# A change to a kernel

A Trainium2 kernel in Tile. Each change is traced through the code before it is run; then its result is given, and at the end why.

## The inputs

From the reference program:

~~~python
D_MODEL = 1024
BATCH = 1
SEQ = 512
DEPTH = 2
N_GROUPS = 4
HEADS = 4
HEAD_DIM = 64
D_GROUP = HEADS * HEAD_DIM
D_MIX = N_GROUPS * D_GROUP
D_FF = 2816
Q_BLOCK = 128
ROPE_THETA = 10000.0
MLA_Q_RANK = 256
MLA_KV_RANK = 128
MLA_D_NOPE = 64
MLA_D_ROPE = 32
MLA_D_V = 64
NSA_CMP_LEN = 32
NSA_CMP_STRIDE = 16
NSA_SEL_LEN = 64
NSA_N_SEL = 8
NSA_N_INIT = 1
NSA_N_LOCAL = 2
NSA_WINDOW = 512
DSA_TOPK = 256
DSA_IDX_HEADS = 8
DSA_IDX_DIM = 32
DN_ALPHA = (2.0 * DEPTH) ** 0.25
DN_BETA = (8.0 * DEPTH) ** -0.25
LN_EPS = 1e-5
RMS_EPS = 1e-6
NEG_INF = -1e30
FORCE_SCORE = 1e4
D_IN = sum(w for _, w in IN_SPLITS)
DEPTH_2 = 1
SSM_EXPAND = 2
SSM_D_INNER = SSM_EXPAND * D_MODEL
SSM_HEAD_DIM = 64
SSM_HEADS = SSM_D_INNER // SSM_HEAD_DIM
SSM_GROUPS = 4
SSM_HEADS_PER_GROUP = SSM_HEADS // SSM_GROUPS
SSM_D_STATE = 128
SSM_CONV = 4
SSM_CHUNK = 128
SSM_BC_DIM = SSM_GROUPS * SSM_D_STATE
SSM_CONV_DIM = SSM_D_INNER + 2 * SSM_BC_DIM
SSM_NORM_GROUP = SSM_D_INNER // SSM_GROUPS
def setup_inputs(seed=0):
    out = dict(first_inputs(seed))
    for name, value in second_inputs(seed + 1).items():
        if name != "x":
            out[name + "_2"] = value
    return out
def setup_inputs(seed=0):
    import zlib
    import numpy as np
    out = dict(_drawn_inputs(seed))
    spreads = {}
    factors = {'mla_q_norm': 6.572,
     'mla_kv_norm': 4.177,
     'group_norm_g': 2.876,
     'ssm_conv_b_2': 4.273,
     'lru_b_r_2': 29.215,
     'lru_b_i_2': 8.0,
     'ssm_norm_w_2': 2.695,
     'lru_conv_b_2': 3.137}
    for name, (base, spread) in spreads.items():
        noise = np.random.default_rng([zlib.crc32(name.encode()), seed]).standard_normal(out[name].shape)
        drawn = base * np.exp(spread * noise) if base else spread * noise
        out[name] = jnp.asarray(drawn.astype(out[name].dtype))
    for name, factor in factors.items():
        out[name] = (out[name] * factor).astype(out[name].dtype)
    return out
~~~

## The kernel

This version passes the check below. Parts that the changes do not touch are left out, as marked.

~~~python
from collections import deque
from contextlib import ExitStack
import numpy as np
import concourse.bass as bass
import concourse.tile as tile
from concourse import mybir
F32 = mybir.dt.float32
F32R = mybir.dt.float32r
BF = mybir.dt.bfloat16
I32 = mybir.dt.int32
AF = mybir.ActivationFunctionType
OP = mybir.AluOpType
AX = mybir.AxisListType
P = 128
S = 512
NT = 4
KD = 8
# ... lines 18 to 24 stand in the diff
_VECS = {}
_NV = [0]
def _vec(name, n):
    _VECS[name] = _NV[0]
    _NV[0] += n
for _l in range(2):
    for _n in ("ln1_g", "ln1_b", "ln2_g", "ln2_b", "ln3_g", "ln3_b", "group_norm_g"):
# ... lines 32 to 35 left out
for _n, _w in (("norm1_w", 8), ("norm2_w", 8), ("norm_f_w", 8), ("b_gate", 16), ("cw", 96), ("cb", 24),
# ... lines 37 to 47 left out
TOK_GROUPS = (("dsa", 1324, 1748), ("dsaq", 1068, 1324), ("mla", 0, 416), ("nsaq", 416, 736), ("nsak", 736, 1068),
              ("sbv", 2260, 2516))
def _col_blocks(w):
    k, c = w.shape
    return w.reshape(k // P, P, c // P, P).transpose(2, 1, 0, 3).reshape(c // P, P, k)
# ... lines 53 to 58 stand in the diff
    f = np.float32
    p = np.arange(P)[:, None]
    j = np.arange(P)[None, :]
    t = np.arange(S).astype(f)
    out = {
        "ident": p == j, "tri": p <= j, "ntri": -(p >= j).astype(f),
        "causal": np.where(j > p, f(NEG), f(0)), "strict": np.where(j <= p, f(NEG), f(0)),
        "ssd": np.where(j < p, f(NEG), f(0)),
    }
    tok = np.arange(NT)[None, :, None] * P + np.arange(P)[:, None, None]
    ok = (16 * np.arange(31) + 31)[None, None, :] <= tok
    out["cmpneg"] = np.where(ok, f(0), f(NEG)).reshape(P, 124)
    out["cmpok"] = ok.reshape(P, 124)
    for d in (64, 32):
        inv = f(10000.0) ** (-np.arange(0, d, 2, dtype=f) / f(d))
        ang = t[:, None] * inv[None, :]
        c, s = np.cos(ang).astype(f), np.sin(ang).astype(f)
        for n, a in ((f"c{d}", np.concatenate([c, c], 1)), (f"s{d}", np.concatenate([-s, s], 1))):
            out[n] = a.reshape(NT, P, d).transpose(1, 0, 2).reshape(P, NT * d)
    return np.concatenate([np.asarray(out[n], f) for n in _CST], axis=1)
def _pair_selectors():
    sel = np.zeros((64, 16, 2, 64), np.float32)
# ... lines 81 to 84 left out
    return sel.reshape(64, 16 * P)
def _layouts(a):
    o = {}
    o["x"] = a["x"][0].T.reshape(KD, P, S).transpose(1, 0, 2)
    ffn_in, ffn_out, grp = [], [], {n: [] for n, _, _ in TOK_GROUPS}
    sbqk, uq, ukv, wc1, wc2, wout = [], [], [], [], [], []
    vec = np.zeros((P, NVEC), np.float32)
    def put(name, v):
# ... lines 93 to 99 stand in the diff
            grp[n].append(_row_blocks(w[:, c0:c1]))
        sbqk.append(_col_blocks(w[:, 1748:2260]))
        uq.append(_row_blocks(a["mla_w_uq"][l]))
        ukv.append(a["mla_w_ukv"][l])
        c1 = [a[f"nsa_cmp_{n}1"][l].reshape(32, 64, 64).transpose(1, 0, 2).reshape(64, 2048) for n in ("wk", "wv")]
        wc1.append(np.concatenate(c1, 0))
        k2, v2 = a["nsa_cmp_wk2"][l], a["nsa_cmp_wv2"][l]
        wc2.append(np.concatenate([np.concatenate([k2, k2], 1), np.concatenate([v2, v2], 1)], 0))
        wout.append(_col_blocks(a["w_out"][l]))
        for n in ("ln1_g", "ln1_b", "ln2_g", "ln2_b", "ln3_g", "ln3_b", "group_norm_g", "mla_q_norm", "mla_kv_norm"):
# ... lines 110 to 116 stand in the diff
        o["g_" + n] = np.stack(grp[n])
    o["sbqk"], o["uq"], o["ukv"], o["wc1"], o["wc2"] = map(np.stack, (sbqk, uq, ukv, wc1, wc2))
    o["wout"] = np.stack(wout)
    w = a["w_in_2"][0]
    o["w_gate"] = _col_blocks(w[:, :2048])
    o["w_z"] = _col_blocks(w[:, 2048:4096])
    o["w_xbc"] = _col_blocks(w[:, 4096:7168])
    o["w_dt"] = _row_blocks(w[:, 7168:7200])
    o["w_lx"] = _col_blocks(w[:, 7200:8480])
    o["w_ly"] = _col_blocks(w[:, 8480:9760])
    o["w_ri"] = np.concatenate([a["lru_w_r_2"][0], a["lru_w_i_2"][0]], 2)
    o["w_ossm"] = _col_blocks(a["w_out_ssm_2"][0])
    o["w_olru"] = _col_blocks(a["w_out_lru_2"][0])
    o["w_o2"] = _col_blocks(a["w_out_2"][0])
    for n in ("norm1_w", "norm2_w", "ssm_norm_w"):
        put(n, _cols(a[n + "_2"][0]))
    put("norm_f_w", _cols(a["norm_f_w_2"]))
    put("b_gate", _cols(a["b_branch_gate_2"][0]))
    put("cw", a["ssm_conv_w_2"][0].reshape(4, 24, P).transpose(2, 1, 0).reshape(P, 96))
    put("cb", _cols(a["ssm_conv_b_2"][0]))
    put("ssm_d", _cols(np.repeat(a["ssm_d_2"][0], 64)))
    put("lw", a["lru_conv_w_2"][0].reshape(4, 10, P).transpose(2, 1, 0).reshape(P, 40))
# ... lines 139 to 142 left out
    put("dt_bias", np.broadcast_to(a["ssm_dt_bias_2"][0][None], (P, 32)))
    put("a_log", np.broadcast_to(a["ssm_a_log_2"][0][None], (P, 32)))
# ... lines 145 to 147 left out
    return {n: np.ascontiguousarray(v) for n, v in o.items()}
class Slot:
    def __init__(self, ap, free, i):
        self.ap_, self.free, self.i = ap, free, i
# ... lines 152 to 159 left out
class Engine:
    def __init__(self, engine):
        self.engine = engine
# ... lines 163 to 168 left out
class Core:
    def __init__(self, nc):
        for n in ("tensor", "vector", "scalar", "gpsimd", "sync"):
            setattr(self, n, Engine(getattr(nc, n)))
def interleave(streams):
    done = [0] * len(streams)
    live = set(range(len(streams)))
    def when(j):
        _, units, start, end = streams[j]
# ... lines 178 to 185 left out
class Outcome:
    def __init__(self, net, g, b):
        self.net = net
        nc = net.nc
        g, b = net.v(g, 0, KD), net.v(b, 0, KD)
        self.cols = net.small("fcol")
        self.gains, self.consts = net.small("fgain"), net.small("fcon")
        self.g2, self.gb = self.cols[:, :KD], self.cols[:, KD:2 * KD]
        g1 = self.cols[:, 2 * KD:3 * KD]
        nc.vector.tensor_tensor(g1, g, g, op=OP.mult)
        nc.vector.tensor_reduce(self.gains[:, 0:1], g1, op=OP.add, axis=AX.X)
        nc.vector.tensor_scalar(self.g2, g1, 2.0, None, op0=OP.mult)
        nc.vector.scalar_tensor_tensor(self.gb, g, 2.0, b, op0=OP.mult, op1=OP.mult)
        nc.vector.tensor_reduce(self.gains[:, 1:2], self.gb, op=OP.add, axis=AX.X)
        nc.vector.tensor_tensor(g1, b, b, op=OP.mult)
        nc.vector.tensor_reduce(self.gains[:, 2:3], g1, op=OP.add, axis=AX.X)
        p = net.ps("fcp")
        nc.tensor.matmul(p[:, :3], net.mean, self.gains[:, :3], start=True, stop=True)
        nc.vector.tensor_scalar(self.consts[:, :3], p[:, :3], 0.5, None, op0=OP.mult)
        self.last = self.consts[:, 4:8].rearrange("p (o k) -> p o k", o=2)
        nc.vector.tensor_scalar(self.last, self.cols[:, :2 * KD].rearrange("p (o k) -> p o k", o=2)[:, :, KD - 2:],
                                1.0 / 1024, None, op0=OP.mult)
        self.g = g
        self.totals = [net.running(n) for n in ("fq", "fg", "fb")]
    def take(self, x, k, c):
        net = self.net
# ... lines 212 to 214 left out
        if k >= KD - 2:
            for t in range(c.start, c.stop, P):
                i = t // P
                mm(self.sums[:, i:i + 1], sq[:, t:t + P], net.part, start=False, stop=True, skip_group_check=True)
                mm(self.sums[:, 4 + i:12 + i:4], x[:, t:t + P], self.last[:, :, k - KD + 2], start=False, stop=True, skip_group_check=True)
            return
        net.add_in(self.totals[0], sq, c)
        for total, gain in zip(self.totals[1:], (self.g2, self.gb)):
            t = net.begin(total)
            if total[1]:
                net.nc.vector.scalar_tensor_tensor(t, x, gain[:, k:k + 1], t, op0=OP.mult, op1=OP.add)
            else:
                net.nc.vector.tensor_scalar(t, x, gain[:, k:k + 1], None, op0=OP.mult)
                total[1].add(0)
        if k == KD - 3:
            self.sums = net.ps("fsums")
            for o, total in enumerate(self.totals):
                for t in range(NT):
                    mm(self.sums[:, 4 * o + t:4 * o + t + 1], total[0][:, t * P:(t + 1) * P], net.part, start=o + t == 0,
                       stop=True, skip_group_check=True)
            self.totals.clear()
    def norm(self, mu, r, c):
        net, tt, stt = self.net, self.net.nc.vector.tensor_tensor, self.net.nc.vector.scalar_tensor_tensor
        n = mu.shape[1]
        q, a, b = (self.sums[:, o + c.start // P:o + c.start // P + n] for o in (0, 4, 8))
        st = net.small("fst")
        v, t = st[:, :n], st[:, 4:4 + n]
        stt(v, mu, self.consts[:, 0:1], a, op0=OP.mult, op1=OP.add)
        tt(v, v, mu, op=OP.mult)
        tt(v, v, q, op=OP.add)
        tt(v, v, r, op=OP.mult)
        stt(t, mu, self.consts[:, 1:2], b, op0=OP.mult, op1=OP.add)
        tt(v, v, t, op=OP.add)
        tt(v, v, r, op=OP.mult)
        net.nc.vector.tensor_scalar(v, v, self.consts[:, 2:3], 1e-6, op0=OP.add, op1=OP.add)
        self.st, self.r = st, net.rsqrt(st, 0, 16, 32, n)
    def spread(self):
# ... lines 252 to 257 stand in the diff
        self.lower = self.nc.vector
        self.cp = ctx.enter_context(tc.tile_pool(name="cp", bufs=1))
        self.ar = ctx.enter_context(tc.tile_pool(name="ar", bufs=1))
        self.wp = ctx.enter_context(tc.tile_pool(name="wp", bufs=1))
        self.sp = ctx.enter_context(tc.tile_pool(name="sp", bufs=1))
        self.pp = ctx.enter_context(tc.tile_pool(name="pp", bufs=1, space=bass.MemoryType.PSUM))
        self.dp = ctx.enter_context(tc.tile_pool(name="dp", bufs=1, space=bass.MemoryType.DRAM))
        self.slots = deque(range(NSLOT))
        self.banks = deque(range(4))
        self.gbanks = deque(range(4, 8))
        self.smalls = deque(range(28))
    def a(self, name, dt=F32):
        i = self.slots.popleft()
        return Slot(self.ar.tile([P, S], dt, name=name, tag=f"s{i}", bufs=1), self.slots, i)
    def ps(self, name):
        i = self.banks.popleft()
        return Slot(self.pp.tile([P, S], F32, name=name, tag=f"b{i}", bufs=1), self.banks, i)
    def pg(self, name):
        i = self.gbanks.popleft()
        return Slot(self.pp.tile([P, S], F32, name=name, tag=f"b{i}", bufs=1), self.gbanks, i)
    def join_banks(self):
        assert len(self.gbanks) == 4
        self.banks.extend(self.gbanks)
        self.gbanks = self.banks
    def part_banks(self):
        assert len(self.banks) == 8
        self.gbanks = deque(self.banks.popleft() for _ in range(4))
    def small(self, name):
        i = self.smalls.popleft()
        return Slot(self.sp.tile([P, 48], F32, name=name, tag=f"m{i}", bufs=1), self.smalls, i)
    def use_tables(self, name):
        with self.tc.issue_after(self.last.ins):
            self.nc.scalar.preload_act_table_set(name)
    def setup(self):
# ... lines 292 to 296 left out
        c = {n: self.cst[:, o:o + w] for n, (o, w) in _CST.items()}
# ... lines 298 to 307 left out
    def setup_later(self):
        nc, c = self.nc, self.c
        with self.tc.issue_after(self.low.ins):
            self.bf = self.cp.tile([P, 4, P], BF, name="bfc")
            for i, n in enumerate(("ident", "causal", "strict", "ssd")):
# ... lines 313 to 317 left out
            nc.vector.tensor_scalar(self.hv, self.vec[:, _VECS["cw"]:_VECS["cw"] + 120], 0.5, None, op0=OP.mult)
            self.ey = self.cp.tile([64, 32], F32R, name="ey")
            nc.vector.tensor_tensor(self.ey, self.ident[:64, :32], self.ident[:64, 32:64], op=OP.add)
    def v(self, name, i=0, n=1):
# ... lines 322 to 328 stand in the diff
        nc = self.nc
        raw = self.wload(src, n)
        hi = self.wp.tile([P, WCH], F32R, name="whi", tag="whi", bufs=4)
        lo = self.wp.tile([P, WCH], F32R, name="wlo", tag="wlo", bufs=4)
# ... lines 333 to 343 stand in the diff
        h, l = self.a(name + "h", F32R), self.a(name + "l", F32R)
        nc.scalar.activation(h, ps, AF.Copy, scale=scale)
        nc.vector.scalar_tensor_tensor(l, ps, scale, h.bitcast(F32), op0=OP.mult, op1=OP.subtract)
        return h, l
    def mm3(self, out, l, r, first, last):
        mm = self.nc.tensor.matmul
        mm(out, l[0], r[0], start=first, stop=False)
        mm(out, l[0], r[1], start=False, stop=False)
        mm(out, l[1], r[0], start=False, stop=last)
    def gemm(self, src, xs, name, m=P):
        out = self.pg(name)
        k, n = 0, len(xs)
        per = min(n, WCH // m)
        parts = -(-n // per)
        per = -(-n // parts)
        while k < n:
            c = min(per, n - k)
            w = self.wchunk(src[:, k * m:(k + c) * m], c * m)
            for i in range(c):
                self.mm3(out[:m], [q[:, i * m:(i + 1) * m] for q in w], xs[k + i], k + i == 0, k + i == n - 1)
            k += c
        return out
    def blocks(self, srcs, xs, name, tail):
        n = len(srcs)
        for m in range(n - tail):
            yield m, ALL, self.gemm(srcs[m], xs, name)
        ws = [(self.kept if m < n - 1 else self.wchunks)(srcs[m], len(xs)) for m in range(n - tail, n)]
        for half in HALVES:
            for i, w in list(enumerate(ws))[::1 if half.start == 0 else -1]:
                out = self.pg(name)
                for k, x in enumerate(xs):
                    self.mm3(out[:, half], w[k], [q[:, half] for q in x], k == 0, k == len(xs) - 1)
                yield n - tail + i, half, out
                del out
    def gemm_head(self, srcs, xs, name, ws=None):
        ws = ws or [self.wchunks(s, len(xs)) for s in srcs]
        outs = [self.pg(name) for _ in srcs]
        for half in HALVES:
            for k, x in enumerate(xs):
                for out, w in zip(outs, ws):
                    self.mm3(out[:, half], w[k], [q[:, half] for q in x], k == 0, k == len(xs) - 1)
        return outs
    def wchunks(self, src, n, m=P, lower=None):
        per = -(-n // -(-n // min(n, WCH // m)))
        out = []
        for k in range(0, n, per):
            c = min(per, n - k)
            w = self.wchunk(src[:, k * m:(k + c) * m], c * m, lower or self.nc.gpsimd)
            out += [[q[:, i * m:(i + 1) * m] for q in w] for i in range(c)]
        return out
    def kept(self, src, n):
        out = []
        for k in range(0, n, 8):
            c = min(8, n - k)
            raw = self.wload(src[:, k * P:(k + c) * P], c * P)
            for j in range(0, c, 4):
                w = min(4, c - j) * P
                hi, lo = self.a("kwh", F32R), self.a("kwl", F32R)
                r = raw[:, j * P:j * P + w]
                self.nc.scalar.copy(hi[:, :w], r)
                self.nc.gpsimd.tensor_tensor(lo[:, :w], r, hi[:, :w].bitcast(F32), op=OP.subtract)
                out += [[q[:, i * P:(i + 1) * P] for q in (hi, lo)] for i in range(w // P)]
        return out
    def gemm_tok(self, src, xs, n, name, head=False):
        outs = [self.pg(f"{name}{t}") for t in range(NT)]
        kn = len(xs)
        if head:
            ws = self.wchunks(src, kn, n)
            for ts in ((0, 1), (2, 3)):
                for k in range(kn):
                    for t in ts:
                        self.mm3(outs[t][:, :n], [q[:, t * P:(t + 1) * P] for q in xs[k]], ws[k], k == 0, k == kn - 1)
            return outs
        k = 0
        per = min(kn, WCH // n)
        while k < kn:
            c = min(per, kn - k)
            w = self.wchunk(src[:, k * n:(k + c) * n], c * n)
# ... lines 422 to 427 left out
    def rsqrt(self, st, v, r, t, w):
# ... lines 429 to 431 left out
        for _ in range(3):
# ... lines 433 to 442 left out
    def token_sums(self, out, q, c, scale, start=True):
        for i, t in enumerate(range(c.start, c.stop, P)):
            self.nc.tensor.matmul(out[:, i:i + 1], q[:, t:t + P], scale[:, :1], start=start, stop=True,
                                  skip_group_check=not start)
# ... lines 447 to 450 left out
    def inv_rms(self, q, scale, eps, c=ALL):
# ... lines 452 to 456 left out
        nc.vector.tensor_scalar(st[:, :n], vp[:, :n], scale, eps, op0=OP.mult, op1=OP.add)
        r = self.rsqrt(st, 0, 16, 32, n)
        rp = self.ps("rbc")
        self.spread(rp, r, n)
        return rp
# ... lines 462 to 477 left out
    def running(self, name):
        return [None, set(), name]
    def begin(self, total):
# ... lines 481 to 489 stand in the diff
        shift, halves, left = None, [], {0: KD, 256: KD}
        for m, c, p in blocks:
            for t in range(c.start, c.stop, 256):
                left[t] -= 1
            nc.vector.scalar_tensor_tensor(x[m][:, c], x[m][:, c], scale, p[:, c], op0=OP.mult, op1=OP.add)
            del p
            if m < 4:
                self.add_in(total, x[m], c)
                if m == 3:
# ... lines 499 to 501 left out
                    for k in range(4):
                        nc.vector.tensor_tensor(x[k], x[k], shift, op=OP.subtract)
                        self.square_in(q, x[k], ALL)
                        if then:
                            fused.take(x[k], k, ALL)
                continue
            nc.vector.tensor_tensor(x[m][:, c], x[m][:, c], shift[:, c], op=OP.subtract)
            if not any(left.values()):
# ... lines 510 to 512 left out
            if then:
                fused.take(x[m], m, c)
            if left[c.start]:
                continue
            n = (c.stop - c.start) // P
            sums = fused.sums[:, 16 + 8 * (c.start // 256):] if then else self.ps("sums")
            self.token_sums(sums, rest[0], c, self.part, not then)
            self.token_sums(sums[:, 4:], q[0], c, self.part, not then)
            st = self.small("lnst")
            mu, v = st[:, :n], st[:, 4:4 + n]
            nc.vector.tensor_scalar(mu, sums[:, :n], -1.0, None, op0=OP.mult)
            nc.vector.tensor_tensor(v, mu, sums[:, :n], op=OP.mult)
            nc.vector.scalar_tensor_tensor(v, sums[:, 4:4 + n], eps, v, op0=OP.add, op1=OP.add)
            r = self.rsqrt(st, 4, 16, 32, n)
            if then:
                fused.norm(mu, r, c)
            nc.vector.tensor_tensor(mu, mu, r, op=OP.mult)
            del sums
            rm = self.ps("rbc")
            self.spread(rm, r, n)
            self.spread(rm[:, 256:], mu, n)
# ... lines 534 to 546 stand in the diff
            nc.vector.tensor_tensor(y, y, rm[:, 256:], op=OP.add)
# ... lines 548 to 553 stand in the diff
                    nc.scalar.activation(y, y, AF.Identity, scale=self.v(g, k), bias=self.v(b, k))
# ... lines 555 to 576 stand in the diff
            nc.vector.scalar_tensor_tensor(x[m][:, c], p[:, c], scale, x[m][:, c], op0=OP.mult, op1=OP.add)
            del p
            self.square_in(q, x[m], c)
# ... lines 580 to 587 stand in the diff
            for k in range(KD):
# ... lines 589 to 610 stand in the diff
        c = self.c[f"c{d2}"][:, t * d2:(t + 1) * d2].rearrange("p (o s d) -> p o s d", o=1, s=2)
        s = self.c[f"s{d2}"][:, t * d2:(t + 1) * d2].rearrange("p (o s d) -> p o s d", o=1, s=2)
        tmp = self.a(name)[:, :nh * d2].rearrange("p (h s d) -> p h s d", h=nh, s=2)
        nc.vector.tensor_tensor(tmp, z[:, :, ::-1, :], s.to_broadcast([P, nh, 2, d]), op=OP.mult)
        nc.vector.tensor_tensor(out, z, c.to_broadcast([P, nh, 2, d]), op=OP.mult)
        nc.vector.tensor_tensor(out, out, tmp, op=OP.add)
    def halves(self, ap, nh):
        return ap.rearrange("p (h s d) -> p h s d", h=nh, s=2)
    def transpose4(self, srcs, name, rows=P):
        out = self.ps(name)
        for t, s in enumerate(srcs):
            self.nc.tensor.transpose(out[:rows, t * P:(t + 1) * P], s, self.ident)
        return out
    def evac(self, ps, name, rows=P, scale=1.0, dt=F32, eng="act"):
        o = self.a(name, dt)
        if eng == "act":
            self.nc.scalar.activation(o[:rows], ps[:rows], AF.Copy, scale=scale)
        else:
            self.nc.vector.tensor_scalar(o[:rows], ps[:rows], scale, None, op0=OP.mult)
        return o
    def softmax_units(self, score, vals, scale, finish):
        nc = self.nc
        for qb in range(NT):
# ... lines 634 to 637 left out
            for h0 in range(0, 4, per):
                hs = range(h0, h0 + per)
                sc = self.ps("sc")
                for i, h in enumerate(hs):
                    score(qb, h, sc[:, i * w:(i + 1) * w], w)
                nc.vector.tensor_reduce(st[:, h0:h0 + per], sc[:, :per * w].rearrange("p (h k) -> p h k", h=per),
                                        op=OP.max, axis=AX.X, negate=True)
                if scale != 1.0:
                    nc.vector.tensor_scalar(st[:, h0:h0 + per], st[:, h0:h0 + per], scale, None, op0=OP.mult)
                p = self.a("sp")
                for i, h in enumerate(hs):
                    nc.scalar.activation(p[:, i * w:(i + 1) * w], sc[:, i * w:(i + 1) * w], AF.Exp, scale=scale,
                                         bias=st[:, h:h + 1], accum_out=st[:, 4 + h:5 + h])
                for k in range(per * (qb + 1)):
                    nc.tensor.transpose(sc[:, k * P:(k + 1) * P], p[:, k * P:(k + 1) * P], self.ident)
                ts = self.a("sts")
# ... lines 654 to 690 left out
    def stack_q(self, q):
        nc = self.nc
        st = []
        for t in range(NT):
            o = self.a("qs", F32R)
            o4 = o.rearrange("p (h b d) -> p h b d", h=4, b=2)
            src = q[t].rearrange("p (h d) -> p h d", h=4)
# ... lines 698 to 702 left out
    def stack_k(self, k):
        nc = self.nc
        st = []
        for t in range(NT):
            o = self.a("kst", F32R)
            src = k[t][:, None, :].to_broadcast([P, 2, 64])
            hi = o[:, :P].rearrange("p (b d) -> p b d", b=2)
# ... lines 710 to 714 left out
    def proj(self, src, xs, n, name, head=False):
# ... lines 716 to 724 left out
    def proj_pairs(self, src, xs, name):
        banks = [self.pg(f"{name}{i}") for i in range(2)]
        for k, w in enumerate(self.wchunks(src, len(xs), 256)):
            for t in range(NT):
                out = banks[t // 2][:, (t % 2) * 256:(t % 2 + 1) * 256]
                l = [q[:, t * P:(t + 1) * P] for q in xs[k]]
                for i, (a, b) in enumerate(((0, 0), (0, 1), (1, 0))):
                    self.nc.tensor.matmul(out, l[a], w[b], start=k + i + t % 2 == 0, stop=k == len(xs) - 1 and i == 2,
                                          skip_group_check=True)
        return [self.evac(b, name, eng=("act", "dve")[i]) for i, b in enumerate(banks)]
    def index_scores(self, z):
# ... lines 736 to 739 left out
        for t in range(NT):
# ... lines 741 to 746 left out
            src = ri[:, None, 256:288].to_broadcast([P, 2, 32])
            nc.vector.tensor_copy(kk[:, 0:2], src)
            nc.vector.tensor_tensor(kk[:, 2:4], src, kk[:, 0:2].bitcast(F32), op=OP.subtract)
            if t:
                qt = []
                for i in range(2):
                    qi = self.a("qi", F32R)
                    q4 = qi.rearrange("p (h b i) -> p h b i", h=4, b=4)
                    src = ri[:, i * P:(i + 1) * P].rearrange("p (h i) -> p h i", h=4)
# ... lines 756 to 808 left out
        nc, io = self.nc, self.io
# ... lines 810 to 839 left out
    def compress(self, l, zt):
        nc, io = self.nc, self.io
# ... lines 842 to 871 left out
        hr = self.a("hr")
# ... lines 873 to 881 left out
    def compressed(self, qt, cmp, gt, y4):
# ... lines 883 to 885 left out
        for qb in range(NT):
# ... lines 887 to 907 left out
            ts = self.a("cts")
# ... lines 909 to 956 left out
    def mix(self, l, xs):
        nc, io = self.nc, self.io
        self.use_tables("natural_log_exp_and_others")
        self.lower = nc.gpsimd
# ... lines 961 to 1051 left out
        def nsa():
            qt, kts, vs, cmp = nsa_in
            nsa_in.clear()
# ... lines 1055 to 1062 left out
        self.join_banks()
        interleave([(latent(), 11, 0.0, 0.3), (prepare(), 9, 0.0, 0.3), (nsa(), 26, 0.3, 1.0),
                    (self.stick_breaking(sq, sk, zv, Y), 20, 0.3, 1.0), (dsa(), 11, 0.6, 1.0)])
        self.part_banks()
        ys = []
# ... lines 1068 to 1076 stand in the diff
        t = self.a(name)
        e, d, s, q = (t[:, i * w:(i + 1) * w] for i in range(4)) if w <= 128 else None
        nc.vector.scalar_tensor_tensor(e, v, -1.0, v, op0=OP.mult, op1=OP.min)
        nc.scalar.activation(e, e, AF.Exp)
# ... lines 1081 to 1091 left out
    def conv(self, p, w, b, name):
        nc = self.nc
        y = self.a(name)
        nc.scalar.activation(y, p, AF.Identity, scale=w[:, 3:4], bias=b)
# ... lines 1096 to 1103 left out
    def spill(self, tiles, name):
        d = self.dp.tile([P, len(tiles), S], F32, name=name)
        for i, t in enumerate(tiles):
            self.nc.sync.dma_start(d[:, i], t)
        tiles.clear()
        return d
    def fetch(self, d, i, name):
        t = self.a(name)
        self.nc.scalar.dma_start(t, d[:, i])
        return t
# ... lines 1114 to 1120 left out
    def recurrent(self, xs):
        nc, io = self.nc, self.io
        sp8 = self.rates
        rs, ius, gys = [], [], []
        def gates(j, u, us):
# ... lines 1126 to 1131 left out
            last = nc.scalar.activation(i, pi, AF.Sigmoid, bias=self.v("b_i", j))
# ... lines 1133 to 1136 left out
        first = self.gemm_head([io["w_lx"][0], io["w_ly"][0], io["w_lx"][1]], xs, "plx")
        before = None
        for j in range(10):
# ... lines 1140 to 1152 left out
            last = nc.scalar.activation(q, q, AF.Sigmoid, scale=2.0 * (2.0 / np.pi) ** 0.5)
# ... lines 1154 to 1156 left out
        last = gates(9, *before)
# ... lines 1158 to 1161 left out
        def gate(i, after):
# ... lines 1163 to 1167 left out
        for j in range(10):
# ... lines 1169 to 1177 left out
            if j < KD:
                t, last = gate(j, sigmoids)
                nc.sync.dma_start(ds[:, j], t)
                del t
        ys = []
        with self.tc.issue_after(last.ins), self.tc.issue_after(decay.ins):
            for j in range(10):
                a, t = rs[j]
                last = nc.scalar.activation(t, t, AF.Sqrt)
# ... lines 1187 to 1200 left out
    def ssd(self, xs):
        nc, io = self.nc, self.io
# ... lines 1203 to 1205 left out
        raw = self.evac(self.gemm(io["w_dt"], xs, "pdt", m=32), "dtr", rows=32)
# ... lines 1207 to 1240 left out
        ys = []
        for g in range(4):
# ... lines 1243 to 1292 left out
            for p in range(4):
                yd = self.ps("yd")
                for i in range(2):
                    r = 2 * p + i
                    h = 8 * g + r
                    rp = self.ps("rp")
# ... lines 1299 to 1302 left out
                    for c in range(NT):
                        nc.scalar.activation(lm[:, c * P:(c + 1) * P], rp[:, c * P:(c + 1) * P], AF.Exp,
                                             bias=ncs[:, c * 32 + h:c * 32 + h + 1])
# ... lines 1306 to 1324 left out
                pz = self.gemm(io["w_z"][4 * g + p], xs, "pz")
                t = self.a("tz")
                nc.scalar.activation(t, pz, AF.Tanh, scale=0.5)
# ... lines 1328 to 1332 left out
                yg.append(y)
                del y, s, t, pz
            del cb, ct, xdt, st, sel, selr
            rp = self.inv_rms(q, 1.0 / 512, 4e-6)
            for p in range(4):
                nc.vector.tensor_tensor(yg[p], yg[p], rp, op=OP.mult)
                ys.append(self.split_scaled(yg[p], self.v("ssm_norm_w", 4 * g + p), "ysp"))
            del yg, rp, q
        return ys
    def second(self, x, xs):
        nc, io = self.nc, self.io
        dx = self.spill(x, "dx")
        self.lower = nc.gpsimd
        dl, ds = self.recurrent(xs)
        ys = self.ssd(xs)
        self.lower = nc.vector
        xs.clear()
        o = []
        for m in range(KD):
            p = self.gemm(io["w_ossm"][m], ys, "pos")
            g, l = self.fetch(ds, m, "fg"), self.fetch(dl, m, "fl")
            nc.vector.scalar_tensor_tensor(g, g, 1.0, p, op0=OP.add, op1=OP.mult)
            nc.vector.tensor_tensor(g, g, l, op=OP.add)
            o.append(self.split(g, "o2"))
# ... lines 1357 to 1385 stand in the diff
    with ExitStack() as ctx:
        Net(tc, ctx, io).run()
def kernel(**inputs):
    import concourse.bacc as bacc
    from concourse.bass_utils import run_bass_kernel_spmd
    arrays = {f"in_{n}_dram": v for n, v in _layouts({n: np.asarray(v) for n, v in inputs.items()}).items()}
    nc = bacc.Bacc("TRN2", target_bir_lowering=False, num_devices=1)
    io = {n[3:-5]: nc.dram_tensor(n, v.shape, mybir.dt.from_np(v.dtype), kind="ExternalInput").ap()
          for n, v in arrays.items()}
    io["out"] = nc.dram_tensor("out_0_dram", (P, KD, S), F32, kind="ExternalOutput").ap()
# ... lines 1396 to 1399 left out
    return np.ascontiguousarray(got.transpose(2, 1, 0).reshape(1, S, KD * P))
~~~

## The check

Each version is built for the chip and then run in the instruction-level simulator with its race detector on. The run must end, and the outputs must be finite and agree with the reference within bounds. A version can fail by a data race, a semaphore race, a deadlock, NaN or inf, wrong values, a read of memory that it has not written, or a refusal by the build. The simulator fills memory that was never written with NaN and refuses most reads of bytes that still belong to an earlier tile. Tile gives a tile its slot at its first write; tiles of one tag take their slots in the order in which the code first writes them, while other ready work may be reordered; a deadlock over slots is found when the kernel is built.

## Change 1, to the kernel above

~~~diff
--- before.py
+++ after.py
@@ -18,7 +18,7 @@
 ALPHA = 2.0 ** 0.5
 NEG = -1e30
 SENT = -3e38
-NSLOT = 73
+NSLOT = 67
 ALL = slice(0, S)
 HALVES = (slice(0, 256), slice(256, S))
 WCH = 1024
@@ -53,6 +53,13 @@
 def _row_blocks(w):
     k, c = w.shape
     return w.reshape(k // P, P, c).transpose(1, 0, 2).reshape(P, k // P * c)
+def _units(gate, up):
+    out = []
+    for w in (gate, up):
+        k, c = w.shape
+        q = w.reshape(2, k // 2 // P, P, c // 2 // P, 2, P)
+        out.append(q.transpose(3, 0, 2, 4, 1, 5).reshape(c // 2 // P, 2, P, k))
+    return np.concatenate(out, 1).transpose(0, 2, 1, 3).reshape(c // 2 // P, P, 4 * k)
 def _cols(v):
     return v.reshape(-1, P).T
 def _constants():
@@ -93,7 +100,7 @@
         vec[:, _VECS[name]:_VECS[name] + v.shape[1]] = v
     for l in range(2):
         for i in (1, 2):
-            ffn_in.append(np.concatenate([_col_blocks(a[f"ffn{i}_w1"][l]), _col_blocks(a[f"ffn{i}_w3"][l])], 2))
+            ffn_in.append(_units(a[f"ffn{i}_w1"][l], a[f"ffn{i}_w3"][l]))
             ffn_out.append(_col_blocks(a[f"ffn{i}_w2"][l]))
         w = a["w_in"][l]
         for n, c0, c1 in TOK_GROUPS:
@@ -110,7 +117,7 @@
             put(f"{n}{l}", _cols(a[n][l]))
         pos = a["nsa_cmp_pos"][l].T
         put(f"pos{l}", np.concatenate([pos, pos], 0))
-    ffn_in.append(np.concatenate([_col_blocks(a["w_ffn_in_2"][0][:, :2816]), _col_blocks(a["w_ffn_in_2"][0][:, 2816:])], 2))
+    ffn_in.append(_units(a["w_ffn_in_2"][0][:, :2816], a["w_ffn_in_2"][0][:, 2816:]))
     ffn_out.append(_col_blocks(a["w_ffn_out_2"][0]))
     o["ffn_in"], o["ffn_out"] = np.stack(ffn_in), np.stack(ffn_out)
     for n in grp:
@@ -252,6 +259,79 @@
         rp = self.net.pg("rpb")
         self.net.spread(rp, self.r, self.r.shape[1])
         return rp
+class Unit:
+    def __init__(self, net, src):
+        self.net, self.src = net, src
+        self.raw, self.kept, self.banks, self.sums = {}, {}, {}, {}
+    def load(self, q):
+        i = "abcd".index(q)
+        self.raw[q] = self.net.wload(self.src[:, i * WCH:(i + 1) * WCH], WCH)
+        return self.raw[q]
+    def halves(self, raw, lower):
+        net = self.net
+        hi = net.wp.tile([P, WCH], F32R, name="whi", tag="whi", bufs=4)
+        lo = net.wp.tile([P, WCH], F32R, name="wlo", tag="wlo", bufs=4)
+        net.nc.scalar.copy(hi, raw)
+        lower.tensor_tensor(lo, raw, hi.bitcast(F32), op=OP.subtract)
+        return hi, lo
+    def weights(self, p):
+        net, raw = self.net, self.raw
+        dve, pool = net.nc.vector, net.nc.gpsimd
+        if p in self.kept:
+            return self.kept.pop(p)
+        if p == 1:
+            return self.halves(self.load("a"), dve)
+        if p == 2:
+            return self.halves(self.load("b"), pool)
+        if p == 5:
+            s = raw["s"] = net.wp.tile([P, WCH], F32, name="wraw", tag="wraw", bufs=6)
+            c, d = self.load("c"), self.load("d")
+            dve.tensor_tensor(s, c, d, op=OP.add)
+            w = self.halves(s, pool)
+            pool.tensor_tensor(c, raw["a"], c, op=OP.subtract)
+            dve.tensor_tensor(s, s, raw["a"], op=OP.subtract)
+            return w
+        if p == 6:
+            return self.halves(raw["s"], dve)
+        if p == 3:
+            dve.tensor_tensor(raw["b"], raw["b"], raw["s"], op=OP.subtract)
+            return self.halves(raw["b"], dve)
+        return self.halves(raw["c" if p == 7 else "d"], pool)
+    def product(self, p, xs):
+        net, sums = self.net, self.sums
+        nc, tt = net.nc, net.nc.vector.tensor_tensor
+        hi, lo = self.weights(p)
+        place = {5: "c", 3: "c", 2: "b"}.get(p, "a")
+        if place not in self.banks:
+            self.banks[place] = net.pg("pu")
+        bank = self.banks[place]
+        fresh = p in (1, 2, 5)
+        for f in range(2):
+            for k, (x, c) in enumerate(xs):
+                w = slice((4 * f + k) * P, (4 * f + k + 1) * P)
+                for j, (l, r) in enumerate(((hi, x[0]), (hi, x[1]), (lo, x[0]))):
+                    nc.tensor.matmul(bank[:, HALVES[f]], l[:, w], r[:, c], start=fresh and f + k + j == 0,
+                                     stop=f == 1 and k == 3 and j == 2, skip_group_check=True)
+        if p in (1, 5, 6):
+            s = sums[p] = net.a(f"su{p}")
+            nc.scalar.copy(s, bank)
+        elif p in (2, 3):
+            s = sums[{2: 1, 3: 6}[p]]
+            tt(s, bank, s, op=OP.add)
+            nc.scalar.activation(s, s, AF.Silu)
+            del self.banks[place]
+        elif p == 7:
+            tt(sums[5], bank, sums[5], op=OP.add)
+            self.out = [net.a("hr") for _ in range(2)]
+            for o, h in zip(self.out, HALVES):
+                tt(o[:, HALVES[1]], sums[6][:, h], sums[5][:, h], op=OP.mult)
+            del sums[5], sums[6]
+        else:
+            for o, h in zip(self.out, HALVES):
+                tt(o[:, HALVES[0]], sums[1][:, h], bank[:, h], op=OP.mult)
+            self.banks.clear()
+            sums.clear()
+            return self.out
 class Net:
     def __init__(self, tc, ctx, io):
         self.tc, self.nc, self.io = tc, Core(tc.nc), io
@@ -322,7 +402,7 @@
         o = _VECS[name] + i
         return self.vec[:, o:o + n]
     def wload(self, src, n):
-        raw = self.wp.tile([P, WCH], F32, name="wraw", tag="wraw", bufs=3)
+        raw = self.wp.tile([P, WCH], F32, name="wraw", tag="wraw", bufs=6)
         self.nc.sync.dma_start(raw[:, :n], src)
         return raw
     def wchunk(self, src, n, lower=None):
@@ -333,11 +413,11 @@
         nc.scalar.copy(hi[:, :n], raw[:, :n])
         (lower or self.lower).tensor_tensor(lo[:, :n], raw[:, :n], hi[:, :n].bitcast(F32), op=OP.subtract)
         return hi, lo
-    def split(self, x, name):
+    def split(self, x, name, lower=None, c=ALL):
         nc = self.nc
         h, l = self.a(name + "h", F32R), self.a(name + "l", F32R)
-        self.last = nc.scalar.copy(h, x)
-        self.low = nc.vector.tensor_tensor(l, x, h.bitcast(F32), op=OP.subtract)
+        self.last = nc.scalar.copy(h[:, c], x[:, c])
+        self.low = (lower or nc.vector).tensor_tensor(l[:, c], x[:, c], h[:, c].bitcast(F32), op=OP.subtract)
         return h, l
     def split_scaled(self, ps, scale, name):
         nc = self.nc
@@ -481,9 +561,28 @@
         if total[0] is None:
             total[0] = self.a(total[2])
         return total[0]
+    def quarter_sums(self, ys, i, ops):
+        dve, pool = self.nc.vector, self.nc.gpsimd
+        ts = {n: self.a(f"t{n}") for n in (5, 6, 7, 4)}
+        for o in range(2):
+            k, c = 2 * i + o, HALVES[o]
+            t = {n: q[:, c] for n, q in ts.items()}
+            (a1, a2), (b1, b2) = ([ys[j][:, h] for h in HALVES] for j in (k, k + 4))
+            dve.tensor_tensor(t[5], a2, a1, op=OP.subtract)
+            dve.tensor_tensor(t[6], b2, t[5], op=OP.subtract)
+            pool.tensor_tensor(t[7], b2, a2, op=OP.subtract)
+            pool.tensor_tensor(t[4], b1, t[6], op=OP.subtract)
+        for n, lower in ((5, dve), (6, dve), (7, pool), (4, pool)):
+            q = self.split(ts.pop(n), f"t{n}", lower)
+            ops[n] += [(q, c) for c in HALVES]
+    def quarters(self, xs):
+        ops = {n: [] for n in range(1, 8)}
+        ops[1] = [(q, HALVES[0]) for q in xs[:4]]
+        ops[2], ops[3] = ([(q, c) for q in xs[4:]] for c in HALVES)
+        return ops
     def operands(self):
         return [(self.a(f"x{k}h", F32R), self.a(f"x{k}l", F32R)) for k in range(KD)]
-    def layer_norm(self, blocks, x, scale, g, b, eps, then=None):
+    def layer_norm(self, blocks, x, scale, g, b, eps, then=None, feed=False):
         nc = self.nc
         total, q, rest = self.running("tot"), self.running("qs"), self.running("rest")
         fused = Outcome(self, g, b) if then else None
@@ -534,13 +633,16 @@
             halves.append((c, rm, fused.spread() if then else None))
             del rm
         xs = self.operands()
+        ops = self.quarters(xs) if feed else None
         while halves:
-            self.apply_norm(x, xs, halves.pop(0), g, b, then)
-        return xs
-    def apply_norm(self, x, xs, half, g, b, then):
+            self.apply_norm(x, xs, halves.pop(0), g, b, then, ops)
+        return ops or xs
+    def order(self, c, ops):
+        return (0, 4, 1, 5, 2, 6, 3, 7) if ops and c.start else range(KD)
+    def apply_norm(self, x, xs, half, g, b, then, ops):
         nc = self.nc
         c, rm, q = half
-        for k in range(KD):
+        for k in self.order(c, ops):
             y = x[k][:, c]
             h, l = (o[:, c] for o in xs[k])
             nc.vector.tensor_tensor(y, y, rm[:, :256], op=OP.mult)
@@ -548,6 +650,8 @@
             if then:
                 nc.scalar.activation(y, y, AF.Identity, scale=self.v(g, k), bias=self.v(b, k))
                 self.scaled_operand(y, self.v(then, k), q[:, :256], h, l)
+            elif ops and c.start and k < 4:
+                nc.scalar.activation(y, y, AF.Identity, scale=self.v(g, k), bias=self.v(b, k))
             else:
                 nc.scalar.activation(h, y, AF.Identity, scale=self.v(g, k), bias=self.v(b, k))
                 if k % 2:
@@ -555,22 +659,31 @@
                 else:
                     nc.vector.tensor_scalar(y, y, self.v(g, k), self.v(b, k), op0=OP.mult, op1=OP.add)
                 nc.gpsimd.tensor_tensor(l, y, h.bitcast(F32), op=OP.subtract)
+            if ops and c.start and k in (5, 7):
+                self.quarter_sums(x, k // 2 - 2, ops)
     def scaled_operand(self, x, w, r, h, l):
         nc = self.nc
         y = self.a("rn")[:, :r.shape[1]]
         nc.vector.scalar_tensor_tensor(y, x, w, r, op0=OP.mult, op1=OP.mult)
         nc.scalar.copy(h, y)
         nc.gpsimd.tensor_tensor(l, y, h.bitcast(F32), op=OP.subtract)
-    def rms_end(self, x, xs, q, w, c):
+    def rms_end(self, x, xs, ys, ops, q, w, c):
         nc = self.nc
         rp = self.inv_rms(q, 1.0 / 1024, 1e-6, c)
         n = c.stop - c.start
-        for k in range(KD):
-            self.scaled_operand(x[k][:, c], self.v(w, k), rp[:, :n], *(o[:, c] for o in xs[k]))
+        for k in self.order(c, ops):
+            y = ys[k][:, c]
+            nc.vector.scalar_tensor_tensor(y, x[k][:, c], self.v(w, k), rp[:, :n], op0=OP.mult, op1=OP.mult)
+            if k >= 4 or not c.start:
+                h, l = (o[:, c] for o in xs[k])
+                nc.scalar.copy(h, y)
+                nc.gpsimd.tensor_tensor(l, y, h.bitcast(F32), op=OP.subtract)
+            if c.start and k in (5, 7):
+                self.quarter_sums(ys, k // 2 - 2, ops)
     def rms_norm(self, blocks, x, scale, w, out=None):
         nc = self.nc
         q = self.running("qs")
-        xs, left = [], {0: KD, 256: KD}
+        ops, left = None, {0: KD, 256: KD}
         for m, c, p in blocks:
             for t in range(c.start, c.stop, 256):
                 left[t] -= 1
@@ -580,8 +693,10 @@
             if left[c.start]:
                 continue
             if out is None:
-                xs = xs or self.operands()
-                self.rms_end(x, xs, q[0], w, c)
+                if not ops:
+                    xs, ys = self.operands(), [self.a("rn") for _ in range(KD)]
+                    ops = self.quarters(xs)
+                self.rms_end(x, xs, ys, ops, q[0], w, c)
                 continue
             rp = self.inv_rms(q[0], 1.0 / 1024, 1e-6, c)
             n = c.stop - c.start
@@ -589,22 +704,35 @@
                 nc.vector.scalar_tensor_tensor(x[k][:, c], x[k][:, c], self.v(w, k), rp[:, :n], op0=OP.mult, op1=OP.mult)
                 (nc.sync, nc.scalar)[k % 2].dma_start(out[:, k, c], x[k][:, c])
             del rp
-        return xs
-    def up(self, i, j):
-        return [self.io["ffn_in"][i, j, :, h * 1024:(h + 1) * 1024] for h in range(2)]
-    def ffn(self, i, xs, head=None):
+        return ops
+    def ffn(self, i, ops, x, home, units=()):
         nc, io = self.nc, self.io
-        hid = []
-        first = self.gemm_head(self.up(i, 0) + self.up(i, 1)[:1], xs, "pu", head)
-        for j in range(22):
-            pg, pu = (first.pop(0) if first else self.gemm(w, xs, "pu") for w in self.up(i, j))
-            s = self.a("sl")
-            nc.scalar.activation(s, pg, AF.Silu)
-            nc.vector.tensor_tensor(s, s, pu, op=OP.mult)
-            hid.append(self.split(s, f"h{j}"))
-            del pg, pu, s
-        xs.clear()
+        n = 11
+        plan = [(0, 1), (0, 2), (1, 1), (1, 2)] + [(0, p) for p in (5, 6, 3, 7)] + [(1, 5), (0, 4)] + [(1, p) for p in (6, 3, 7)]
+        for u in range(2, n):
+            plan += [(u, 1), (u, 5), (u, 2), (u - 1, 4), (u, 6), (u, 3), (u, 7)]
+        plan.append((n - 1, 4))
+        units = dict(units)
+        raw, hid = [], []
+        self.join_banks()
+        for u, p in plan:
+            if u not in units:
+                units[u] = Unit(self, io["ffn_in"][i, u])
+            hidden = units[u].product(p, ops[p])
+            if u == n - 1:
+                ops[p].clear()
+            if hidden:
+                raw += hidden
+                del hidden, units[u]
+            while raw and len(self.slots) > 8 + 2 * len(units) + 2 * (n - 1 - u):
+                hid.append(self.split(raw.pop(0), "hd", (nc.vector, nc.gpsimd)[len(hid) % 2]))
+        while raw:
+            hid.append(self.split(raw.pop(0), "hd", (nc.vector, nc.gpsimd)[len(hid) % 2]))
+        self.part_banks()
+        self.refill(x, home)
         yield from self.blocks([io["ffn_out"][i, m] for m in range(KD)], hid, "po", 2)
+    def refill(self, x, home):
+        x.extend(self.fetch(home, k, f"X{k}") for k in range(KD))
     def rope(self, out, z, t, nh, d, name="rp"):
         nc = self.nc
         d2 = 2 * d
@@ -1068,9 +1196,10 @@
         for g in range(4):
             ys += self.group_out([y(g, t) for t in range(NT)], lambda i: self.v(f"group_norm_g{l}", 2 * g + i), f"ys{g}")
         return ys
-    def mixer(self, l, xs):
+    def mixer(self, l, xs, x, home):
         ys = self.mix(l, xs)
         self.lower = self.nc.vector
+        self.refill(x, home)
         yield from self.blocks([self.io["wout"][l, m] for m in range(KD)], ys, "pw", 4)
     def softplus(self, v, w, name):
         nc = self.nc
@@ -1357,29 +1486,39 @@
             del g, l, p
         ys.clear()
         x = [self.fetch(dx, k, f"xr{k}") for k in range(KD)]
-        xs = self.rms_norm(self.blocks([io["w_o2"][m] for m in range(KD)], o, "po2", 4), x, 0.5, "norm2_w")
+        ops = self.rms_norm(self.blocks([io["w_o2"][m] for m in range(KD)], o, "po2", 4), x, 0.5, "norm2_w")
         o.clear()
-        self.rms_norm(self.ffn(4, xs), x, 1.0, "norm_f_w", out=io["out"])
+        home = self.spill(x, "dy")
+        self.rms_norm(self.ffn(4, ops, x, home), x, 1.0, "norm_f_w", out=io["out"])
     def start(self):
-        x, xs, head = [], [], []
-        srcs = self.up(0, 0) + self.up(0, 1)[:1]
+        x, xs = [], []
+        units = {u: Unit(self, self.io["ffn_in"][0, u]) for u in range(2)}
         for k in range(KD):
             x.append(self.a(f"X{k}"))
             self.nc.sync.dma_start(x[k], self.io["x"][:, k, :])
-            if k in (0, 2, 4):
-                head.append(self.wchunks(srcs[k // 2], KD, lower=self.nc.vector))
-            xs.append(self.split(x[k], f"x{k}"))
+            if k in (0, 4):
+                p = 1 + k // 4
+                units[0].kept[p] = units[0].weights(p)
+            xs.append(self.split(x[k], f"x{k}", c=ALL if k >= 4 else HALVES[0]))
+        ops = self.quarters(xs)
+        for i in range(2):
+            self.quarter_sums(x, i, ops)
         self.setup()
         self.setup_later()
-        return x, xs, head
+        return ops, units
     def first(self):
-        x, xs, head = self.start()
+        ops, units = self.start()
+        x, home = [], self.io["x"]
         for l in range(2):
-            xs = self.layer_norm(self.ffn(2 * l, xs, None if l else head), x, 2 * ALPHA, f"ln1_g{l}", f"ln1_b{l}", 4e-5)
-            xs = self.layer_norm(self.mixer(l, xs), x, ALPHA, f"ln2_g{l}", f"ln2_b{l}", 1e-5)
-            xs = self.layer_norm(self.ffn(2 * l + 1, xs), x, 2 * ALPHA, f"ln3_g{l}", f"ln3_b{l}", 4e-5,
-                                 then="norm1_w" if l else None)
-        return x, xs
+            xs = self.layer_norm(self.ffn(2 * l, ops, x, home, () if l else units), x, 2 * ALPHA, f"ln1_g{l}", f"ln1_b{l}", 4e-5)
+            home = self.spill(x, f"dx{3 * l}")
+            ops = self.layer_norm(self.mixer(l, xs, x, home), x, ALPHA, f"ln2_g{l}", f"ln2_b{l}", 1e-5, feed=True)
+            home = self.spill(x, f"dx{3 * l + 1}")
+            ops = self.layer_norm(self.ffn(2 * l + 1, ops, x, home), x, 2 * ALPHA, f"ln3_g{l}", f"ln3_b{l}", 4e-5,
+                                  then="norm1_w" if l else None, feed=not l)
+            if not l:
+                home = self.spill(x, "dx2")
+        return x, ops
     def run(self):
         self.second(*self.first())
 def build(tc, io):
~~~

### Trace

1. The diff in order.
 - `NSLOT` 73 to 67: the `s{i}` tags in `ar`.
 - `_units`: `ffn_in` becomes [11, P, 4096] per FFN.
 - `Unit`: `load`, `halves`, `weights`, `product`, on tags `wraw`, `whi` and `wlo`, the `b{i}` banks and `s{i}` slots.
 - `wload`: `wraw` bufs 3 to 6.
 - `split`: gains an engine and a column range.
 - `quarter_sums`, `quarters`: new operands in `s{i}`.
 - `layer_norm`, `apply_norm`, `rms_end`, `rms_norm`: return `ops` and reorder k.
 - `ffn`: a plan over 11 units with joined banks. `refill` fetches x back from DRAM.
 - `mixer`, `second`, `start`, `first`: spill x, refill it, and start one unit early.

2. Weight layout. w is [1024, 2816] and reshapes to (2, 4, P, 11, 2, P). `transpose(3, 0, 2, 4, 1, 5)` gives (11, 2, P, 2, 4, P), and the last three dims hold 1024. After the concatenate, a and b are the gate's two K halves, and c and d are those of up. `load` reads columns i*1024, and `(4 * f + k) * P` picks output block f and K block k. The shapes match, and hidden blocks 2u and 2u+1 come out in order.

3. Algebra. Is this a correct seven-product scheme? Weights: P5 uses c+d, P6 uses c+d-a, P3 uses b-(c+d-a), P7 uses a-c, P4 uses d. Operands: t5 = B12-B11, t6 = B22-t5, t7 = B22-B12, t4 = B21-t6. Gate half 0 is P1+P2. Gate half 1 is P1+P6+P5+P3. Up half 1 is P1+P6+P7+P5. Up half 0 is P1+P6+P7+P4. In code, `sums[1]` gets bank b + P1; `sums[6]` (P1+P6) gets bank c (P5+P3); `sums[5]` gets bank a (P1+P6+P7); and P4 ends in bank a. All four agree with the formulas.

4. PSUM flags. `start=fresh and f + k + j == 0` fires once per fresh bank. The Trainium skill's PSUM page says a `first_mm` clears bits over the whole 2 KiB bank for the written quadrants. The f=1 half therefore finds clear bits and overwrites, while P6, P7, P4 and P3 find set bits and add. Reads by ScalarE and VectorE leave the bits alone. No stale sum arises here.

5. Banks. `join_banks` puts 8 in one deque. Live at once are a, b and c of one unit plus a of another, and p in (2, 3) deletes its place, so eight suffice. VectorE ops read one PSUM input each (`tt(s, bank, s)`), and the Pool ops touch only SBUF. Legal.

6. Space. Six fewer slots of 2 KiB free 12 KiB; three more `wraw` buffers of 4 KiB take 12 KiB. The net is zero.

7. `wraw` lifetimes. Which tiles does a unit hold, and until when?
 - a: loaded at p=1, last read at p=5 by `pool.tensor_tensor(c, raw["a"], c, ...)` and `dve.tensor_tensor(s, s, raw["a"], ...)`.
 - b: loaded at p=2, last used at p=3 by `dve.tensor_tensor(raw["b"], raw["b"], raw["s"], ...)`.
 - s, c, d: made at p=5; s lasts to p=3, c to p=7, d to p=4.
 All five carry `tag="wraw"`, `bufs=6`.

8. A middle trip, u=5. At (5,1), d4 and a5 are held. At (5,5), c5, d5 and s5 join: d4, a5, c5, d5, s5 are five. Then a5 is free after `s - a`; (5,2) adds b5, which gives d4, c5, d5, s5, b5, five again. (4,4) frees d4. The steady state fits in six.

9. First trips. The plan starts (0,1), (0,2), (1,1), (1,2), then (0,5). In the first FFN, `start` calls `units[0].weights(1)` and `weights(2)`, so a0 and b0 are loaded there; in later FFNs the plan loads them in the same order. Then (1,1) loads a1 and (1,2) loads b1: four held. (0,5) calls `tile()` for s0 first, but its first write is the add, after `self.load("c")` and `self.load("d")`. By first write: a0, b0, a1, b1, c0, d0 take six slots, and s0 is the seventh.

10. Can any of the six be released before `dve.tensor_tensor(s, c, d, op=OP.add)` writes s0?
 - a0: still read by `s - a`, which needs s0.
 - b0: still read and written at (0,3) with s0.
 - a1: read at (1,5), in ops that follow the first writes of c1, d1 and s1; those come after s0 in the tag's order.
 - b1: used at (1,3) with s1.
 - c0 and d0: inputs of this very add, and read again by p=7 and p=4.
 None can. Reordering ready work does not help, since a1 and b1 precede c0 in the tag's write order, and s1 cannot overtake s0. Does the `kept` path shorten a0 or b0? `kept` stores only the `whi`/`wlo` pair, and `self.raw[q]` still feeds the later ops. The cycle stays closed.

11. `whi`/`wlo` with 4 buffers. At start, two kept pairs are held and nothing else before they are consumed. Within `weights(5)` one pair is made, and its matmuls follow. No second cycle.

12. `ar` slots. At `start`, 8 x + 16 xs + 16 split sums + 4 temporaries = 44 at most. At the end of an FFN: 44 hidden + 8 refilled x + 12 kept halves = 64, plus the running sums, against 67. That is tight; the lines that begin and drop `rest` and the shift are left out, so this stays unresolved.

13. Unwritten bytes. `split` writes only half 0 of xs[0:4] in `start`, and `ops[1]` reads just `HALVES[0]` of them. `ops[2]` and `ops[3]` read xs[4:], which are whole. In `apply_norm`, second-half k<4 skips h and l, matched by the same reads. With `feed` false, `ops` is None and all are written. Covered.

14. DRAM round trip. `spill` writes `dx`, and `refill` reads it through tracked tiles; `io["x"][:, k]` has the same shape. No gap is seen.

15. Weighing. The arithmetic, banks and operand coverage hold. The fault is the prologue: seven `wraw` tiles must live together in six slots, on every schedule and in every FFN. The forecast is a slot deadlock reported while the kernel is built. The close `ar` count is a weaker second risk.

Verdict before the run: it deadlocks (chance of passing: 4 in 100).

### Result

The version deadlocked.

~~~text
DeadlockException: Deadlock detected!
Tile wraw_331 (needed by I-336, InstTensorTensor from kernel.py::173) is waiting for a slot of tag 'wraw' (without tag= or offset=, a tile's tag is its name) of pool 'wp' (bufs=6); all of that tag's slots are held by wraw_104, wraw_265, wraw_298, wraw_332, wraw_334, wraw_74.
If the tiles on a line above must be live at the same time, raise bufs= for their tag or give some of them another tag.
  line 1535, in kernel: with tile.TileContext(nc) as tc:
~~~

## Trying a fix

Steps 9 and 10 found it: wraw_331 is s0, wanted by I-336; the six holders are a0 (wraw_74), b0 (wraw_104), a1 (wraw_265), b1 (wraw_298), c0 (wraw_332) and d0 (wraw_334). The repair must delay b1 until a0 is free, which costs no space.

~~~diff
--- before.py
+++ after.py
@@ -709,5 +709,5 @@
         nc, io = self.nc, self.io
         n = 11
-        plan = [(0, 1), (0, 2), (1, 1), (1, 2)] + [(0, p) for p in (5, 6, 3, 7)] + [(1, 5), (0, 4)] + [(1, p) for p in (6, 3, 7)]
+        plan = [(0, 1), (0, 2), (1, 1), (0, 5), (1, 2)] + [(0, p) for p in (6, 3, 7)] + [(1, 5), (0, 4)] + [(1, p) for p in (6, 3, 7)]
         for u in range(2, n):
             plan += [(u, 1), (u, 5), (u, 2), (u - 1, 4), (u, 6), (u, 3), (u, 7)]
~~~

At (0, 5) the tag holds a0, b0, a1, c0, d0 and s0, exactly six. The two subtractions release a0 before (1, 2) loads b1, again six. At (1, 5) the set is d0, a1, b1, c1, d1, s1, still six. Bank and `ar` counts do not grow, and each product still precedes its users. The count has no slack, and a wrong value or race hidden by the failed build remains the larger risk. Chance of passing: 77 in 100.

The patched version deadlocked.

~~~text
DeadlockException: Deadlock detected!
Tile kwh_22430 (needed by I-22432, InstTensorCopy from kernel.py::173) is waiting for a slot of tag 's13' of pool 'ar' (bufs=1); all of that tag's slots are held by kwh_22406.
Tile kwl_22427 (needed by I-22429, InstTensorTensor from kernel.py::173) is waiting for a slot of tag 's26' of pool 'ar' (bufs=1); all of that tag's slots are held by kwl_22407.
Tile po_22735 (needed by I-22736, InstMatmult from kernel.py::173) is waiting for a slot of tag 'b7' of pool 'pp' (bufs=1); all of that tag's slots are held by po_22452.
Tile whi_23208 (needed by I-23210, InstTensorCopy from kernel.py::173) is waiting for a slot of tag 'whi' (without tag= or offset=, a tile's tag is its name) of pool 'wp' (bufs=4); all of that tag's slots are held by whi_22999, whi_23005, whi_23011, whi_23188.
[cut]
~~~

### A second try, on top of the first

The `wraw` deadlock is gone; one it hid shows. The message is cut. In `kept`, 22 operands make six pairs; by id, kwh_22406 and kwl_22407 are pair one, kwl_22427 pair five and kwh_22430 pair six. Views likely do not hold a Slot, so a first-in-first-out list wraps at the tenth request: nine slots were free, twelve are needed. Pair one is read until po_22735, which waits for b7 behind po_22452, whose matmuls need the last pairs. `rpb` takes a bank between them, closing the cycle in the fused FFN. whi_23208 is likely downstream. 44 hidden and 8 x leave 15; `first` still holds `units`, and each `self.out` pins two spent `hr` slots: four lost. `product` must give `self.out` up; that restores thirteen without growing NSLOT.

~~~diff
--- before.py
+++ after.py
@@ -332,5 +332,6 @@
             self.banks.clear()
             sums.clear()
-            return self.out
+            out, self.out = self.out, None
+            return out
 class Net:
     def __init__(self, tc, ctx, io):
~~~

The splits of `raw` become the last use of the `hr` tiles, so units 0 and 1 return four slots. Thirteen free slots then cover the twelve kept halves, and pair six no longer waits for pair one. The patch changes no arithmetic. Margin is one slot, and every later slot number shifts, so temporaries may fall on kept slots in a new order; a value error or race not yet reached by the failed builds also remains possible. Chance of passing: 69 in 100.

The patched version passed the check.

The run confirms the two patches together; it was not made on a chip. Both cure their faults: the first by order, the second by giving back the slot numbers of dead tiles. The splits of `raw` were already the last use of the `hr` tiles; what the second patch changes is when their Slots are dropped. The first gives up running unit 1's P2 before unit 0's P5, in each FFN. That views do not hold a Slot was a guess at left-out lines, and two of the six slots behind "nine slots were free" are not itemised. The run bears the repair out, not that exact count.

## Why change 1 failed

The deciding rule for `wraw`, as the check states it, is that one tag's tiles take slots in first-write order. Before the change each FFN weight chunk served only its own splits, so three buffers sufficed there; the change keeps chunks alive across products.

The second fault follows from the same rule through Python references. An `s{i}` number returns to the list when its Slot is dropped, but a tile put there still waits for every reader of the earlier tile. `kept` likely drops its Slots while their views are still to be read, so it is safe only if the list does not come round within the call, or if those reads can be scheduled earlier. With 73 slots, and no `Unit` in `first` holding `hr` Slots, the list was longer.

Cutting `NSLOT` to 67 and pinning four slots made it come round. In the FFN with `then`, `spread` also takes a bank, so the last half-block shares its bank with the first and cannot run early. Giving up `self.out` restores the distance.

On a chip. The build stops while the instructions are being ordered, so no program exists and nothing reaches a chip.

The trace in hindsight. The forecast of a slot deadlock in `wraw` was right; steps 9 and 10 decided it. Step 7 names the last use of b one line early: `self.halves(raw["b"], dve)` reads it after the subtraction, still within p=3, so no count changes. Step 12's "44 at most" holds as a bound; counting each `ts.pop` gives a peak of 8 + 16 + 8 + 9 = 41, if views hold no Slot. Its end-of-FFN sum of 64 omits the four `hr` slots that `units` in `first` kept pinned, and it asks whether the slots suffice in number, not whether `kept` meets its own tiles again. That weaker second risk of step 15 proved real: once `wraw` was mended, the build deadlocked in `ar`. The patched version passes with the same 67 slots. Step 15's "in every FFN" follows from the code for later FFNs, but was not run.

To carry over. When a change lets tiles of one tag outlive several steps, list them in first-write order through the prologue as well as the steady state, and check that at least one holder can be released without the tile that exceeds `bufs`. When it also shrinks a pool whose slots are handed out by Python references, look for objects that outlive their use, and for views read after their slot number has gone back.
